# A change to a kernel

A Trainium2 kernel in raw Bass. Each change is traced through the code before it is run; then its result is given, and at the end why.

## The inputs

From the reference program:

~~~python
D_MODEL = 1024
BATCH = 1
SEQ = 512
DEPTH = 1
CHUNK = 64
EPS = 1e-6
SSD_WIDTH = D_MODEL // 2
SSD_HEAD_DIM = 64
SSD_HEADS = SSD_WIDTH // SSD_HEAD_DIM
SSD_GROUPS = 2
SSD_HEADS_PER_GROUP = SSD_HEADS // SSD_GROUPS
SSD_STATE = 128
CONV_WIDTH = 4
SSD_CONV_CH = SSD_WIDTH + 2 * SSD_GROUPS * SSD_STATE
DIFF_WIDTH = D_MODEL - SSD_WIDTH
DIFF_HEADS = 4
DIFF_VDIM = DIFF_WIDTH // DIFF_HEADS
DIFF_QKDIM = DIFF_VDIM // 2
ROPE_DIM = DIFF_QKDIM // 4
ROPE_THETA = 500000.0
Q_BLOCK = 128
QK_COLS = DIFF_HEADS * 2 * DIFF_QKDIM
SPLITS = (SSD_WIDTH,
          SSD_WIDTH + SSD_CONV_CH,
          SSD_WIDTH + SSD_CONV_CH + SSD_HEADS,
          SSD_WIDTH + SSD_CONV_CH + SSD_HEADS + QK_COLS,
          SSD_WIDTH + SSD_CONV_CH + SSD_HEADS + 2 * QK_COLS)
IN_COLS = SPLITS[-1] + DIFF_WIDTH
MIX_WIDTH = SSD_WIDTH + DIFF_WIDTH
PEER_HEADS = 8
N_KEYS = 128
N_EXPERTS = N_KEYS * N_KEYS
PEER_KEY_DIM = 256
PEER_HALF = PEER_KEY_DIM // 2
PEER_TOPK = 16
def setup_inputs(seed: int = 0) -> dict:
    key = jax.random.key(seed)
    ks = jax.random.split(key, 24)
    f32 = jnp.float32
    nrm = lambda k, shape, sc: jax.random.normal(k, shape, f32) * sc
    L = DEPTH
    dt0 = jnp.exp(jax.random.uniform(ks[5], (L, SSD_HEADS), f32) * (math.log(0.1) - math.log(0.001)) + math.log(0.001))
    return {
        'x': nrm(ks[0], (BATCH, SEQ, D_MODEL), 1.0),
        'mix_norm_w': 1.0 + nrm(ks[1], (L, D_MODEL), 0.05),
        'w_in': nrm(ks[2], (L, D_MODEL, IN_COLS), D_MODEL ** -0.5),
        'conv_w': nrm(ks[3], (L, CONV_WIDTH, SSD_CONV_CH), CONV_WIDTH ** -0.5),
        'conv_b': nrm(ks[4], (L, SSD_CONV_CH), 0.02),
        'dt_bias': dt0 + jnp.log(-jnp.expm1(-dt0)),
        'a_log': jnp.log(jax.random.uniform(ks[6], (L, SSD_HEADS), f32, 1.0, 16.0)),
        'd_skip': 1.0 + nrm(ks[7], (L, SSD_HEADS), 0.1),
        'ssd_norm_w': 1.0 + nrm(ks[8], (L, SSD_WIDTH), 0.05),
        'q_norm_w': 1.0 + nrm(ks[9], (L, DIFF_QKDIM), 0.05),
        'k_norm_w': 1.0 + nrm(ks[10], (L, DIFF_QKDIM), 0.05),
        'lambda_q1': nrm(ks[11], (L, DIFF_QKDIM), 0.1),
        'lambda_k1': nrm(ks[12], (L, DIFF_QKDIM), 0.1),
        'lambda_q2': nrm(ks[13], (L, DIFF_QKDIM), 0.1),
        'lambda_k2': nrm(ks[14], (L, DIFF_QKDIM), 0.1),
        'subln_w': 1.0 + nrm(ks[15], (L, DIFF_VDIM), 0.05),
        'w_out': nrm(ks[16], (L, MIX_WIDTH, D_MODEL), MIX_WIDTH ** -0.5),
        'ffn_norm_w': 1.0 + nrm(ks[17], (L, D_MODEL), 0.05),
        'peer_w_q': nrm(ks[18], (L, D_MODEL, PEER_HEADS * PEER_KEY_DIM), D_MODEL ** -0.5),
        'peer_sub_keys': nrm(ks[19], (L, PEER_HEADS, 2, N_KEYS, PEER_HALF), PEER_HALF ** -0.5),
        'peer_u': nrm(ks[20], (L, N_EXPERTS, D_MODEL), D_MODEL ** -0.5),
        'peer_v': nrm(ks[21], (L, N_EXPERTS, D_MODEL), 0.5),
    }
def setup_inputs(seed=0):
    import zlib
    import numpy as np
    out = dict(_drawn_inputs(seed))
    spreads = {}
    factors = {}
    for name, (base, spread) in spreads.items():
        noise = np.random.default_rng([zlib.crc32(name.encode()), seed]).standard_normal(out[name].shape)
        drawn = base * np.exp(spread * noise) if base else spread * noise
        out[name] = __import__('jax').numpy.asarray(drawn.astype(out[name].dtype))
    for name, factor in factors.items():
        out[name] = (out[name] * factor).astype(out[name].dtype)
    return out
~~~

## The kernel

This version passes the check below. Parts that the changes do not touch are left out, as marked.

~~~python
import math
import numpy as np
import concourse.bass as bass
from concourse import mybir
from contextlib import ExitStack
# ... lines 6 to 11 stand in the diff
P = 128
SEQ, DM = 512, 1024
NB = SEQ // P
KC = DM // P
HALF = 512
SSDW, HD, NH, NG, NST = 512, 64, 8, 2, 128
HPG = NH // NG
CONVW, CONVC = 4, 1024
CB = CONVC // P
DH, QKD, VD = 4, 64, 128
# ... lines 22 to 24 left out
PH, TOPK, NKEY, NEXP = 8, 16, 128, 128 * 128
NSLOT = PH * TOPK
NEG = -3.0e38
NHALFW = 4
RING = 5
LAG = 44
MORE = 8
HB = NB // 2
HT = HB * P
UNIT = 2 * TOPK
NUNIT = HB * NSLOT // UNIT
NTOK = 4
# ... lines 37 to 43 stand in the diff
NROW = R_L + 4 * 64
C_ID, C_IOTA, C_TRI, C_COS, C_SIN = 0, 128, 256, 384, 384 + NB * RD
NCONST = C_SIN + NB * RD
V_MIX, V_SSD, V_SUB, V_CW, V_CB = 0, 8, 12, 13, 13 + CB * CONVW
V_FIRST = V_CB + CB
# ... lines 49 to 51 left out
NCAND = sum((end - first) * n for first, end, n in COVER)
FIRST_OF = [sum((min(a, end) - first) * n for first, end, n in COVER if first < a) for a in range(TOPK)]
def bc(ap, axis, n):
    a = ap.unsqueeze(axis)
    shape = list(a.shape)
    shape[axis] = n
    return a.broadcast_to(shape)
# ... lines 59 to 76 left out
def work_order():
    on = lambda names, b: [(n, b) for n in names.split()]
# ... lines 79 to 81 left out
    def rows(m):
        out = []
        while place[0] < len(stream) and (m or stream[place[0]][0] not in ("ru", "rv")):
            item = stream[place[0]]
            m -= item[0] in ("ru", "rv")
            out.append(item)
            place[0] += 1
        return out
# ... lines 90 to 137 left out
    after = {i: many("x", 9 + i, min(10 + i, 16)) for i in range(8)}
# ... lines 139 to 149 left out
    o += on("v", 2) + on("q2", 1) + on("v", 3) + rows(2) + on("S2", 3) + many("qt", 6, 8) + on("S3", 3) + rows(1)
    at_start = many("W", 8, 9) + rows(2)
    first, second, keys, columns = pick(1)
    between = {9: [first], 10: [second], 11: [keys], 12: [columns] + rows(1)}
    after = {}
    for i in range(8, 16):
        after[i] = many("W", i + 1, min(i + 2, 16)) + (between[i] if i in between else rows({8: 3, 13: 1, 14: 3, 15: 0}[i]))
    after[15] = on("T", 2)
    after[15] += rows(2) + on("N n2", 3) + rows(2) + on("R0", 2) + on("T", 3) + rows(4) + on("R0", 3) + rows(5) + on("R1 Q", 2)
    after[15] += rows(4) + on("F", 2) + rows(1) + on("R1 Q", 3) + many("K", 4, 6) + on("F", 3) + on("U", 2) + many("K", 6, 8) + on("U", 3) + many("kc", 6, 8) + rows(7)
    o += second_attention(8, 16, after, at_start)
    o += many("W", 16, 20) + many("K", 8, 10) + pick(2) + rows(7) + many("W", 20, 24) + many("K", 10, 12)
    o += rows(12) + many("W", 24, 28) + many("K", 12, 14) + pick(3) + rows(9) + many("W", 28, 32) + on("gl", 0) + many("K", 14, 16)
    cost = {"r": 4.9, "y": 4.6, "yc": 4.0, "ru": 1.22, "rv": 1.25, "e": 0.0, "hg": 0.0, "H": 0.2, "w": 0.6, "ws": 1.0, "sel": 0.0, "oh": 1.0}
    work = []
    for n in (9, 11, 13, 15):
        for q, item in enumerate(many("r", 4 * (n // 2), 4 * (n // 2) + 4)):
            work += [item] + rows(4 - (n >= 13))
            if (n, q) == (13, 1):
                work += on("ws", 2)
        work += on("y", n) + rows(2) + on("yc", n) + rows(1)
        if n in (11, 15):
            work += on("e", n)
    first, second, keys, columns = pick(4)
    work += [first] + on("sel", 0) + rows(9) + on("oh", 0) + [second] + rows(3) + on("oh", 1) + [keys, columns]
    work += rows(1) + on("ws", 3)
    spent, w = 0.0, 0
    for j in range(FIRSTJ):
        o += on("gl", j) if j else []
        while w < len(work) and spent < 3.44 * (j + 1):
            o.append(work[w])
            spent += cost[work[w][0]]
            w += 1
    o += work[w:]
    g = 0
    for k, j in enumerate(range(FIRSTJ, NKEY)):
        if 0 < g < NGRP - 1:
            o += on("oh", g + 1)
        o += rows(1)
        if k >= 3:
            o += [("gm", n) for n in range(max(0, g - 3), g) if ("gm", n) not in o]
        o += on("gl", j) + on("og", g)
        g += 1
        if k == 2:
            o += on("sel", 1)
        o += on("gw", j - 1)
        o += rows(1 + (k % 4 == 0))
    o += on("gm", NGRP - 1) + on("gw", NKEY - 1)
    first, second, keys, columns = pick(LATE)
    o += rows(2) + [first] + rows(2) + [second] + rows(1) + [keys] + rows(1) + [columns]
    for n in range(LATE + 1, NUNIT):
        first, second, keys, columns = pick(n)
        o += rows(14) + [first] + rows(14) + [second] + rows(12) + [keys] + rows(6) + [columns] + rows(18)
    o += rows(NSLOT * 2 * HB) + many("fin", 0, 2)
    return o
def block_program(nc, x, x_t, w_in, w_dt, w_out, w_q, keys_t, u, u_t, v, rows, ffn_w, cols, consts, out, away, x_kept):
    ctx = ExitStack()
    with ctx:
        def sb(name, shape, dt=F32):
            return ctx.enter_context(nc.sbuf_tensor(name, shape, dt))
        def sem(name):
            return ctx.enter_context(nc.semaphore(name))
        X = sb("X", [P, NB, DM])
# ... lines 213 to 217 left out
        def part(n, name=None):
# ... lines 219 to 223 left out
        XBC = part(CB * (HT + CONVW - 1), "XBC").rearrange("p (c n) -> p c n", c=CB)
# ... lines 225 to 233 left out
        QT = part(DH * HT, "QT").rearrange("p (h n) -> p h n", h=DH)
# ... lines 235 to 253 left out
        SCA1 = part(4 * HALF).rearrange("p (a n) -> p a n", a=4)
# ... lines 255 to 258 left out
        ISELS = SCR[:, 1152:1664].rearrange("p (b j k) -> p b j k", b=HB, j=2)
        CONST = sb("CONST", [P, 2 * P])
        COLS = sb("COLS", [P, NCOLP])
        IDENT = CONST[:, C_ID:C_ID + P]
        IOTA = CONST[:, C_IOTA:C_IOTA + NKEY]
# ... lines 264 to 276 stand in the diff
        TOPV = SMALL[:, 32:64].rearrange("p (j k) -> p j k", j=2)
        MX = sb("MX", [P, 2, 2])
        NMX = sb("NMX", [P, 2, 2])
        SUMS = sb("SUMS", [P, DH * NB, 2])
        RS = sb("RS", [P, 3, DH])
        NSQ = sb("NSQ", [P, NB, NG + DH])
        LAM = sb("LAM", [P, 6])
# ... lines 284 to 288 left out
        WC = sb("WC", [P, 8])
        G = sb("G", [P, NB, NSLOT])
        IDX = sb("IDX", [P, HB, NSLOT], I32)
        H = sb("H", [P, 2, UNIT])
        HG = sb("HG", [P, 2, UNIT])
        KT3 = sb("KT3", [P, 4, HT])
        SQ = KT3[:, :, :].rearrange("p (b a) n -> p b (a n)", b=2)
        SC_BACK = T8[:, 1].rearrange("p c n -> p (c n)").rearrange("p (a n) -> p a n", a=4)
        def pick_space(kind):
            nh = 4 if kind == 2 else 2
            m, place = (KT3[:, :, :].rearrange("p a n -> p (a n)") if kind == 1 else SCR[:, 0:1152]), [0]
            def part(n):
                place[0] += n
                return m[:, place[0] - n:place[0]]
            oh = KT3[:, :, :].rearrange("p a n -> p (a n)") if kind == 2 else part(HALF)
            cand = oh[:, 416:416 + NCAND] if kind == 1 else part(NCAND)
            return (oh, cand, part(64 * (kind < 2)).rearrange("p (j k) -> p j k", j=2),
                    part(nh * TOPK).rearrange("p (h k) -> p h k", k=TOPK),
                    part(nh * TOPK).bitcast(U32).rearrange("p (h k) -> p h k", k=TOPK),
                    part(2 * nh * TOPK).bitcast(U32).rearrange("p (h j k) -> p h j k", j=2, k=TOPK),
                    part(5 * nh * TOPK).bitcast(U32).rearrange("p (j k) -> p j k", j=5),
# ... lines 310 to 316 stand in the diff
        def u_place(j):
            return X[:, j, :] if j in (2, 3) else STREAM[j % NS]
        BANKS = ctx.enter_context(nc.psum_tensor("BANKS", [P, 8, HALF], F32))
        PS = [BANKS[:, i, :] for i in range(8)]
        ld_x = [sem(f"ld_x{i}") for i in range(NB)]
        xw_done, sq_v, f_act = sem("xw_done"), sem("sq_v"), sem("f_act")
        ld_t, ld_cols, diag_ready, scale_full = [sem("ld_t0"), sem("ld_t1")], sem("ld_cols"), sem("diag_ready"), sem("scale_full")
        ld_t_upper, w_first, ld_t_first = sem("ld_t_upper"), sem("w_first"), sem("ld_t_first")
        ld_id, ld_par, ld_fw, ld_keys, ones_set = (sem(n) for n in ("ld_id", "ld_par", "ld_fw", "ld_keys", "ones_set"))
        w_full = [sem(f"w_full{i}") for i in range(NHALFW)]
        sq_done, rs_half, rs_done, y_ready, t_full, t_done = (sem(n) for n in (
            "sq_done", "rs_half", "rs_done", "y_ready", "t_full", "t_done"))
        proj_full, proj_free, fill_full, fill_done, conv_done, xc_done, halo_done = (sem(n) for n in (
            "proj_full", "proj_free", "fill_full", "fill_done", "conv_done", "xc_done", "halo_done"))
        dt_step, dt_act, da_ready = sem("dt_step"), sem("dt_act"), sem("da_ready")
        dab_ready, ssd_in, ssd_in_free, seg_full, seg_ready, seg_exp = (sem(n) for n in (
            "dab_ready", "ssd_in", "ssd_in_free", "seg_full", "seg_ready", "seg_exp"))
        m_ready, xdt_ready, y_full, yoff_full, st_full, y_free, st_ready, y_sq = (sem(n) for n in (
            "m_ready", "xdt_ready", "y_full", "yoff_full", "st_full", "y_free", "st_ready", "y_sq"))
        qk_ready, qk_sq = sem("qk_ready"), sem("qk_sq")
        ut_full, ut_done = sem("ut_full"), sem("ut_done")
        sc_full, mx_ready, exp_done, at_ready, att_full, att_done, pv_full, o_sq = (sem(n) for n in (
            "sc_full", "mx_ready", "exp_done", "at_ready", "att_full", "att_done", "pv_full", "o_sq"))
        yrs_half, yrs_done = sem("yrs_half"), sem("yrs_done")
        res_full, res_free = sem("res_full"), sem("res_free")
        q2_full, q2_done, ks_full, ks_done = (sem(n) for n in ("q2_full", "q2_done", "ks_full", "ks_done"))
        chosen, g_raw, g_exp, idx_ready = (sem(n) for n in ("chosen", "g_raw", "g_exp", "idx_ready"))
        ld_upper = sem("ld_upper")
        t_late, dense_keys, n_half, f_half = sem("t_late"), sem("dense_keys"), sem("n_half"), sem("f_half")
# ... lines 346 to 353 stand in the diff
        x_away, x_back, masked = sem("x_away"), sem("x_back"), sem("masked")
        dve_seq, lam_step, lam_act = sem("dve_seq"), sem("lam_step"), sem("lam_act")
        ORDER = work_order()
        nth = lambda names: {s: i for i, s in enumerate(s for s in ORDER if s[0] in names)}
        JOB = {s: n for s, n in nth(("x", "dt", "acs", "z", "q", "k", "v", "qt")).items()}
        fills = [s for s in JOB if s[0] == "x" and s[1] >= CB]
        JOB = {s: n for n, s in enumerate(s for s in JOB if s not in fills)}
        NORMS, TURNS, ROOTS = nth(("N", "F")), nth(("T",)), nth(("q1", "k1", "N"))
        SQUARES, RES = nth(("qs", "ks")), nth(("R0", "R1"))
        ROWSEQ = nth(("ru", "rv"))
        KW, JS, done = {}, {}, [0, 0]
        for step, i in ORDER:
# ... lines 366 to 378 left out
        POS = {s: i for i, s in enumerate(ORDER)}
        rows_until = lambda step: sum(s[0] in ("ru", "rv") for s in ORDER[:POS[step]])
        FIRST_V = rows_until(("gm", NGRP - 1))
        def spaces():
            in_use = {"K": RING + 3, "ST": RING + 3, "QT": RING + 4, "SEG": RING + 5, "PP": RING + 5, "V": RING + 6}
            def opened(step, name, at, guard, end):
                first = RING + at // DM if name == "XBC" else rows_until(step) + in_use[name] + 1
# ... lines 386 to 426 left out
                    j = at // HT if at // HT < FIRSTJ else FIRSTJ
                    CLOSED[j] = max(CLOSED.get(j, 0), LAST_IN[(RING + m, at)])
        def row_place(s):
            k, _, _, at, _ = PLACES[s]
# ... lines 431 to 438 stand in the diff
            return (t_done, 2 * KC + TURNS[("T", b)] + 1), (t_late, TURNS[("T", b)] + 1)
        def t_count(b):
            return 2 * TURNS[("T", b)]
        v_bank = lambda b: 1 if b == NB - 1 else 2
# ... lines 443 to 460 left out
        def _(sp):
            def load(b):
                sp.dma_start(X[:, b, :], x[b * P:(b + 1) * P, :]).then_inc(ld_x[b], 16)
# ... lines 464 to 480 left out
            sp.dma_start(ROWS, rows).then_inc(ld_par, 16)
            for n, mat in enumerate(tiles):
# ... lines 483 to 490 left out
                if n == 18:
                    sp.wait_ge(yoff_full, NB - 1)
# ... lines 493 to 496 left out
                if n in (22, 23):
                    sp.wait_ge(ut_full, 2 * NB - 2 * (n == 22))
                    part = slice((n - 22) * PH, (n - 21) * PH)
                    sp.dma_start(KEYS[:, part, :], keys_t[:, part, :]).then_inc(ld_keys if n == 22 else ld_upper, 16)
# ... lines 501 to 503 left out
            sp.wait_ge(f_act, 2 * HB)
            sp.dma_start(x_kept, X[:, HB:NB, :].rearrange("p b n -> p (b n)")).then_inc(x_away, 16)
            for j in range(NKEY):
                if j in (2, 3):
                    sp.wait_ge(x_away, 16)
# ... lines 509 to 517 left out
            for j in range(NKEY):
                if j < NS:
                    sp.wait_ge(hd_full, NKEY - (NKEY - 1 - j) % NS)
                else:
                    if j == NS:
                        sp.wait_ge(hd_full, NKEY)
                        sp.wait_ge(sc_away, 16)
                        sp.dma_start(SC_BACK[:, 1:4, :].rearrange("p a n -> p (a n)"), away).then_inc(sc_back, 16)
                    if j == 2 * NS:
                        sp.wait_ge(gb_full, NGRP)
                        sp.wait_ge(x_away, 16)
                        sp.dma_start(X[:, HB:NB, :].rearrange("p b n -> p (b n)"), x_kept).then_inc(x_back, 16)
                    sp.wait_ge(vd_full, j - NS + 1)
                sp.dma_start(STREAM[j % NS], v_j[j]).then_inc(v_in[j % NS], 16)
            def store_block(b):
                sp.wait_ge(used, ROWSEQ[("rv", (b + 1) * NSLOT - 1)] + 1)
                sp.dma_start(out[b * P:(b + 1) * P, :], X[:, b, :]).then_inc(stored, 16)
            def store_half(b, n):
                sp.wait_ge(out_ready, 2 * (b - HB) + n + 1)
                part = slice(n * HALF, (n + 1) * HALF)
                sp.dma_start(out[b * P:(b + 1) * P, part], X[:, b, part]).then_inc(stored, 16)
# ... lines 539 to 542 left out
            sp.wait_ge(stored, 16 * (HB + 2 * HB))
        @block.tensor
        def _(pe):
# ... lines 546 to 551 left out
            def transpose_block(kind, b):
                for c in range(2):
# ... lines 554 to 559 left out
                    if T_BANK(kind, b):
                        pe.wait_ge(exp_done, 16 * (b // 2 + 1))
                        bank = PS[T_BANK(kind, b) + c]
                    elif (kind, b, c) == (1, 2, 0):
                        pe.wait_ge(y_ready, y_count(1, 2))
                        bank = PS[2]
                    elif kind == 1:
                        bank = bank_01(0 if b == 2 else c, *turned(b)[c])
                    else:
                        bank = bank_01(c, ut_done, 2 * b + c + 1)
# ... lines 570 to 719 left out
            for step, i in ORDER:
# ... lines 721 to 733 left out
                elif step == "dt" and i == 0:
                    pe.wait_ge(ld_par, 48)
                    bank = next_bank()
# ... lines 737 to 745 left out
                elif step == "dt":
                    pe.wait_ge(proj_free, drained("dt", 0))
                    bank = next_bank()
# ... lines 749 to 752 left out
                elif step == "acs":
                    pe.wait_ge(da_ready, 1)
                    bank = next_bank()
# ... lines 756 to 770 left out
                elif step == "qt":
                    half, src, b = i // 4, (Q, K)[(i // 2 + i // 4) % 2], i % 2
                    pe.wait_ge(qk_ready, i + 1)
                    bank = next_bank()
# ... lines 775 to 799 left out
                elif step == "K":
# ... lines 801 to 805 left out
                    bank = bank_01(i % 2, ks_done, i + 1)
# ... lines 807 to 813 left out
                elif step == "gl":
                    if i == 0:
                        pe.wait_ge(y_ready, y_count(1, NB - 1))
# ... lines 817 to 820 left out
                    if i >= 4:
                        pe.wait_ge(ge_done, i - 3)
                        if KW[i - 4]:
                            pe.wait_ge(gw_done, WEIGHED[i - 4] + 1)
                    ub = u_place(i).rearrange("p (c i) -> p c i", i=NKEY)
# ... lines 826 to 828 left out
                    last.then_inc(hd_full, 1)
                elif step == "sel":
                    pe.wait_ge(sel_ready, i + 1)
                    for a, src in enumerate((ISELS[:, i, 0, :], ISELS[:, i, 1, :], G[:, HB + i, :])):
                        last = nc.tensor.transpose(PS[4 + 3 * i][:, a * P:(a + 1) * P], src, IDENT)
# ... lines 834 to 850 stand in the diff
                                        STREAM[j % NS][:, n * HALF:(n + 1) * HALF], start=(j == 0),
                                        stop=(j == NKEY - 1), skip_group_check=True)
            def v_products(j, t):
                for n in range(2):
                    last = v_half(j, t, n)
                return last
            pe.wait_ge(gm_done, NGRP - 2)
            pe.wait_ge(gc_done, sum(g < NGRP - 2 for g in COPIED))
# ... lines 859 to 861 left out
            pe.wait_ge(gm_done, NGRP)
            pe.wait_ge(gc_done, len(COPIED))
            for j in range(3):
                v_products(j, 1).then_inc(vd_full, 1)
            pe.wait_ge(ge_done, NKEY)
            pe.wait_ge(gw_done, len(WEIGHED))
# ... lines 868 to 880 left out
        def _(act):
# ... lines 882 to 894 left out
            for b in (2, 3):
                act.wait_ge(ld_x[b], 16)
                nc.scalar.activation(Y[:, b, :], X[:, b, :], ACT.Square, accum_out=SS[:, b:b + 1]).then_inc(sq_done, 1)
# ... lines 898 to 900 left out
            def drain_bank(dst, func=ACT.Copy, view=None, scale=1.0):
# ... lines 902 to 905 left out
                nc.scalar.activation(dst, src, func, scale=scale).then_inc(proj_free, 1)
            for step, i in ORDER:
                if step == "x":
# ... lines 909 to 914 left out
                    else:
                        act.wait_ge(halo_done, 1)
                        act.wait_ge(fill_full, i - CB + 1)
                        nc.scalar.activation(dst, PS[i % 2][:, 0:HT], ACT.Copy).then_inc(fill_done, 1)
                elif step == "cv":
                    act.wait_ge(conv_done, i + 1)
                    nc.scalar.activation(XC[:, i % CB, :], XC[:, i % CB, :], ACT.Silu,
                                         bias=COLS[:, V_CB + i % CB:V_CB + i % CB + 1]).then_inc(xc_done, 1)
                elif step == "dt" and i == 0:
                    drain_bank(DTT, view=lambda t: t[0:NH, :])
                elif step == "dt":
                    drain_bank(DT[:, :, :].rearrange("p b h -> p (b h)"), view=lambda t: t[:, 0:NB * NH])
                    act.wait_ge(dt_step, 1)
                    nc.scalar.activation(DTS[:, 1], DTS[:, 0], ACT.Exp, scale=-1.0).then_inc(dt_act, 1)
                    act.wait_ge(dt_step, 2)
                    nc.scalar.activation(DTS[:, 3], DTS[:, 2], ACT.Ln).then_inc(dt_act, 1)
                    nc.scalar.activation(AH[:, :], ROWS[:, R_ALOG:R_ALOG + NH], ACT.Exp).then_inc(dt_act, 1)
                    act.wait_ge(lam_step, 2)
                    nc.scalar.activation(LAM[:, 2:4], LAM[:, 0:2], ACT.Exp).then_inc(lam_act, 1)
                elif step == "acs":
                    drain_bank(ACS[:, :, :].rearrange("p b h -> p (b h)"), view=lambda t: t[:, 0:NB * 2 * NH])
                elif step == "ea":
                    act.wait_ge(proj_free, drained("acs", 0))
                    nc.scalar.activation(EACS[:, :, :], ACS[:, :, 0:NH], ACT.Exp).then_inc(dt_act, 1)
                    nc.scalar.activation(CD[:, :, :], ACS[:, :, NH:2 * NH], ACT.Exp).then_inc(dt_act, 1)
                    act.wait_ge(dt_step, 3)
                    nc.scalar.activation(DTE[:, :, :], DTE[:, :, :], ACT.Exp).then_inc(dt_act, 1)
# ... lines 942 to 952 left out
                elif step == "S1":
# ... lines 954 to 957 left out
                    nc.scalar.activation(XS, PS[0][:, :], ACT.Copy).then_inc(ssd_in_free, 1)
                    act.wait_ge(ssd_in, 2 * i + 2)
                    nc.scalar.activation(BM, PS[1][:, 0:NG * P], ACT.Copy).then_inc(ssd_in_free, 1)
# ... lines 961 to 982 left out
                elif step == "qt":
                    half, dst, b = i // 4, (QT, KT)[(i // 2 + i // 4) % 2], i % 2
                    at = (b if dst is QT else 2 * half + b) * P
                    drain_bank(dst[:, :, at:at + P], view=lambda t: t[:, :].rearrange("p (h n) -> p h n", n=P),
                               scale=QKD ** -0.5 if dst is QT else 1.0)
                elif step == "m":
# ... lines 989 to 993 left out
                    nc.scalar.activation(maps, CONST[0:64, 0:P].rearrange("p (j n) -> p j n", j=2), ACT.Copy,
                                         scale=0.0, bias=NEG).then_inc(masked, 1)
# ... lines 996 to 1025 left out
                elif step == "T":
                    act.wait_ge(t_full, t_count(i) + 2)
                    for k in range(4):
                        last = nc.scalar.activation(T8[:, i // 2, 4 + k, i % 2 * P:(i % 2 + 1) * P],
                                                    PS[0 if i == 2 else T_BANK(1, i) + 1][:, k * P:(k + 1) * P], ACT.Copy,
                                                    scale=WC[:, 4 + k:5 + k])
# ... lines 1032 to 1037 left out
                elif step == "U":
                    for c in range(2):
# ... lines 1040 to 1043 left out
                        else:
                            for k in range(4):
                                w = V_FFN + 4 * c + k
                                last = nc.scalar.activation(T8[:, 1, 4 * c + k, i % 2 * P:(i % 2 + 1) * P],
                                                            PS[T_BANK(2, i) + c][:, k * P:(k + 1) * P], ACT.Copy,
                                                            scale=COLS[:, w:w + 1])
                        last.then_inc(ut_done, 1)
                elif step == "F":
                    act.wait_ge(rs_half, 3 + i)
                    nc.scalar.activation(SS[:, i:i + 1], SS[:, i:i + 1], ACT.Sqrt).then_inc(rs_done, 1)
                    if i >= HB:
                        act.wait_ge(rs_done, 3 + i)
                        for c in range(2):
                            part = slice(c * HALF, (c + 1) * HALF)
                            nc.scalar.activation(Y[:, i, part], X[:, i, part], ACT.Copy, scale=SS[:, i:i + 1])\
                                .then_inc(f_act, 1)
                elif step == "W":
# ... lines 1061 to 1065 left out
                    nc.scalar.activation(Q2[:, q_at(i // (2 * PH), i % (2 * PH)), :], PS[w_bank(i)][:, 0:HT], ACT.Copy).then_inc(q2_done, 1)
# ... lines 1067 to 1078 left out
                elif step == "gl":
                    act.wait_ge(hd_full, i + 1)
                    n, bank = KW[i], PS[(i + 2) % 4]
                    if i < FIRSTJ and i in CLOSED:
                        act.wait_ge(used, CLOSED[i] + 1)
                    if n:
                        last = nc.scalar.activation(bank[:, 0:n], bank[:, 0:n], ACT.Gelu)
                    if n < HT:
                        last = nc.scalar.activation(HBUF[:, i, n:HT], bank[:, n:HT], ACT.Gelu)
                    last.then_inc(ge_done, 1)
                elif step == "gm" and JS[i] < NKEY:
                    if i == 0:
# ... lines 1091 to 1126 stand in the diff
                nc.scalar.dma_start(out[(NB - 1) * P:NB * P, part], X[:, NB - 1, part]).then_inc(stored, 16)
        @block.vector
        def _(dve):
            seq = [0]
            def link(ins):
# ... lines 1132 to 1134 left out
            tt, ts, stt = nc.vector.tensor_tensor, nc.vector.tensor_scalar, nc.vector.scalar_tensor_tensor
# ... lines 1136 to 1138 left out
            def evacuate_transposes(b):
                dve.wait_ge(t_full, t_count(b) + 1)
                src = PS[2 if b == 2 else T_BANK(1, b)][:, :].rearrange("p (i n) -> p i n", n=P)
                tt(T8[:, b // 2, 0:4, b % 2 * P:(b % 2 + 1) * P], src, bc(WC[:, 0:4], 2, P), ALU.mult).then_inc(t_done, 1)
# ... lines 1143 to 1146 left out
            for c in (0, 4):
                if c:
                    dve.wait_ge(ld_t_upper, 16)
                part = T8[:, 0, c:c + 4, :]
# ... lines 1151 to 1154 left out
            for half in range(2):
# ... lines 1156 to 1165 left out
                if half:
                    for b in range(2):
                        ts(DIAG[:, b, :], IDENT, SS[:, 2 + b:3 + b], None, ALU.mult).then_inc(diag_ready, 1)
# ... lines 1169 to 1185 left out
            stt(DTS[:, 0], dt, -1.0, dt, ALU.mult, ALU.max).then_inc(dt_step, 1)
            dve.wait_ge(dt_act, 1)
            ts(DTS[:, 2], DTS[:, 1], 1.0, None, ALU.add).then_inc(dt_step, 1)
# ... lines 1189 to 1197 left out
            stt(DA[:, :, :], DT[:, :, :], -1.0, bc(AH[:, :], 1, NB), ALU.mult, ALU.mult).then_inc(da_ready, 1)
# ... lines 1199 to 1251 left out
            def ssd_first(b):
# ... lines 1253 to 1255 left out
                tt(CBM[:, :, :], PS[1][:, NG * P:2 * NG * P].rearrange("p (g n) -> p g n", n=P),
                   bc(TRI, 1, NG), ALU.mult).then_inc(ssd_in_free, 1)
                dve.wait_ge(ssd_in_free, 3 * b + 3)
                tt(hd3(XDT), hd3(XS), bc(DT[:, b, :], 2, HD), ALU.mult).then_inc(xdt_ready, 1)
                dve.wait_ge(xdt_ready, 2 * b + 1)
                if b < NB - 1:
                    dve.wait_ge(dt_act, 6)
                    tt(hd3(XDTE), hd3(XDT), bc(DTE[:, b, :], 2, HD), ALU.mult).then_inc(xdt_ready, 1)
            def ssd_weighted(b):
                for g in range(NG):
                    dve.wait_ge(seg_exp, NG * b + g + 1)
                    m = SEG[:, g, :].rearrange("p (h n) -> p h n", n=P)
                    tt(m, m, bc(CBM[:, g, :], 1, HPG), ALU.mult).then_inc(m_ready, 1)
# ... lines 1269 to 1308 left out
            def choose(b, h):
                n = b * (PH // 2) + h // 2
                _, CAND, _, TOPS, POS, TOPI, _, _ = pick_space(kind_of(n))
# ... lines 1312 to 1325 left out
            def choice_space(n):
                b, q = n // 4, n % 4
                OH, _, ISELU, TOPS, POS, TOPI, PAB, STEP = pick_space(kind_of(n))
# ... lines 1329 to 1331 left out
                oh = OH.rearrange("p (k c) -> p k c", c=TOPK)
                o4 = OH.rearrange("p (h k c) -> p h k c", h=nh, c=TOPK)
                return b, q, nh, to, isel, oh, o4, TOPS, POS, TOPI, PAB, STEP
            def rows_of_choice(n):
                b, q, nh, to, isel, oh, o4, TOPS, POS, TOPI, PAB, STEP = choice_space(n)
# ... lines 1337 to 1353 left out
            def columns_of_choice(n):
                b, q, nh, to, isel, oh, o4, TOPS, POS, TOPI, PAB, STEP = choice_space(n)
                link(tt(oh, bc(IOTA[:, 0:TOPK], 1, nh * TOPK), bc(PAB[:, 4, :], 2, TOPK), ALU.is_equal))
                link(tt(o4, o4, bc(TOPI[:, :, 1, :], 2, TOPK), ALU.mult))
                last = nc.vector.reduce_sum(isel[:, 1, :], oh, AXX)
                if b >= HB:
                    last.then_inc(dense_keys, 1)
                    dve.wait_ge(dense_keys, DENSE[("y", n)] + 1)
                else:
                    link(last)
                    stt(IDX[:, b, q * UNIT:(q + 1) * UNIT], isel[:, 0, :], float(NKEY), isel[:, 1, :],
                        ALU.mult, ALU.add).then_inc(idx_ready, 1)
            def softmax_of(g, n, at):
                g3 = g.rearrange("p (h k) -> p h k", k=TOPK)
# ... lines 1368 to 1386 stand in the diff
                    convolve(i)
                elif step == "hl":
                    dve.wait_ge(conv_done, CB)
                    nc.vector.tensor_copy(XBC[:, :, 0:CONVW - 1], XBC[:, :, HT:HT + CONVW - 1]).then_inc(halo_done, 1)
                    dve.wait_ge(halo_done, 1)
                elif step == "ea":
                    dve.wait_ge(proj_free, drained("acs", 0))
                    tt(DTE[:, :, :], ACS[:, :, NH:2 * NH], ACS[:, :, 0:NH], ALU.subtract).then_inc(dt_step, 1)
# ... lines 1395 to 1455 left out
                elif step == "F":
# ... lines 1457 to 1462 left out
                    for c, signal in enumerate((f_half, y_ready)):
                        part = slice(c * HALF, (c + 1) * HALF)
# ... lines 1465 to 1472 left out
                elif step == "ws":
                    dve.wait_ge(g_exp, EXPS[("e", 4 * i + 3)] + 1)
                    softmax_of(G[:, i, :], PH, 8).then_inc(sel_ready, 1)
                    dve.wait_ge(sel_ready, i - HB + 1)
                elif step in ("ru", "rv"):
# ... lines 1478 to 1484 left out
                    else:
                        xb = X[:, n // 4, :]
                        if i:
                            dve.wait_ge(used, ROWSEQ[("rv", i - 1)] + 1)
                        stt(xb, row, HG[:, n % 2, i % UNIT:i % UNIT + 1], xb, ALU.mult, ALU.add).then_inc(used, 1)
                elif step == "H":
                    dve.wait_ge(used, ROWSEQ[("ru", (i + 1) * UNIT - 1)] + 1)
                    nc.vector.tensor_copy(HG[:, i % 2, :], H[:, i % 2, :]).then_inc(h_ready, 1)
                elif step == "w":
                    g = G[:, i // 4, i % 4 * UNIT:(i % 4 + 1) * UNIT]
                    dve.wait_ge(g_exp, EXPS[("e", i)] + 1)
                    link(softmax_of(g, 2, 24))
                    dve.wait_ge(gelu_done, i + 1)
# ... lines 1498 to 1508 stand in the diff
                    tt(HBUF[:, i, 0:KW[i]], HBUF[:, i, 0:KW[i]], PS[(i + 2) % 4][:, 0:KW[i]], ALU.mult).then_inc(gw_done, 1)
                elif step == "fin":
                    dve.wait_ge(x_back, 16)
                    for n in range(2):
                        dve.wait_ge(acc_full, 2 * i + n + 1)
                        xb = X[:, HB + i, n * HALF:(n + 1) * HALF]
# ... lines 1515 to 1532 left out
def kernel(**inputs):
# ... lines 1534 to 1537 left out
    rows = np.concatenate([vec(n) for n in ("dt_bias", "a_log", "d_skip", "q_norm_w", "k_norm_w",
# ... lines 1539 to 1573 left out
~~~

## The check

Each version is built for the chip and then run in the instruction-level simulator with its race detector on. The run must end, and the outputs must be finite and agree with the reference within bounds. A version can fail by a data race, a semaphore race, a deadlock, NaN or inf, wrong values, a read of memory that it has not written, or a refusal by the build. The simulator fills memory that was never written with NaN and refuses most reads of bytes that still belong to an earlier tile.

## Change 1, to the kernel above

~~~diff
--- before.py
+++ after.py
@@ -6,6 +6,7 @@
 F32 = mybir.dt.float32
 I32 = mybir.dt.int32
 U32 = mybir.dt.uint32
+BF16 = mybir.dt.bfloat16
 ALU = mybir.AluOpType
 ACT = mybir.ActivationFunctionType
 AXX = mybir.AxisListType.X
@@ -37,7 +38,7 @@
 NGRP = HT // NTOK
 FIRSTJ = 64
 LATE = 5
-ACT_FROM = 0, 0
+HIGH = 0xFFFF0000
 COL_Z, COL_XBC, COL_DT, COL_Q, COL_K, COL_V = 0, 512, 1536, 1544, 2056, 2568
 IN_TILES = (COL_XBC, COL_XBC + 512, COL_Z, COL_Q, COL_K, COL_V)
 R_DTB, R_ALOG, R_D, R_QN, R_KN, R_L = 0, 8, 16, 24, 88, 152
@@ -264,13 +265,11 @@
         TRI = TRIC[:, 0:P]
         COS, SIN = TRIC[:, P:P + NB * RD], TRIC[:, P + NB * RD:P + 2 * NB * RD]
         SS = sb("SS", [P, 8 * NB])
-        DT = sb("DT", [P, NB, NH])
-        DTS = sb("DTS", [P, 6, NB * NH])
-        DA = sb("DA", [P, NB, NH])
-        ACS = sb("ACS", [P, NB, 2 * NH])
-        EACS = sb("EACS", [P, NB, NH])
-        DTE = sb("DTE", [P, NB, NH])
-        CD = sb("CD", [P, NB, NH])
+        STEPS = sb("STEPS", [P, 4 * NKEY])
+        ONEHOT_J = STEPS[:, :].bitcast(BF16).rearrange("p (q j t) -> p q j t", q=2, t=NTOK)
+        DTS = STEPS[:, 0:6 * NB * NH].rearrange("p (m n) -> p m n", m=6)
+        ACS = STEPS[:, 192:256].rearrange("p (b n) -> p b n", b=NB)
+        DT, DA, EACS, DTE, CD = (STEPS[:, 256 + 32 * m:288 + 32 * m].rearrange("p (b n) -> p b n", b=NB) for m in range(5))
         AH = sb("AH", [P, NH])
         UV = sb("UV", [P, RING, DM])
         SMALL = sb("SMALL", [P, 64])
@@ -310,7 +309,13 @@
                     part(nh * TOPK).rearrange("p (h k) -> p h k", k=TOPK))
         KEYS_A = Q2F[:, 0:PH * NKEY].rearrange("p (a n) -> p a n", n=NKEY)
         KEYS = Y[:, HB:NB, :].rearrange("p b (a n) -> p (b a) n", n=NKEY)
-        ONEHOT = X[:, HB:NB, :].rearrange("p q (a i k) -> p q a i k", a=2, i=NTOK)
+        ONEHOT_I = X[:, HB:NB, 0:2 * NKEY].bitcast(BF16).rearrange("p q (i t) -> p q i t", t=NTOK)
+        UPPER = X[:, HB:NB, 2 * NKEY:6 * NKEY].rearrange("p q (t j) -> p q t j", t=NTOK)
+        HALVES = X[:, HB:NB, 2 * NKEY:6 * NKEY].bitcast(BF16).rearrange("p q (t j w) -> p q t j w", t=NTOK, w=2)
+        LOWER = X[:, HB:NB, 6 * NKEY:8 * NKEY].bitcast(BF16).rearrange("p q (t j) -> p q t j", t=NTOK)
+        KIJ = KT3[:, 0, :].bitcast(BF16).rearrange("p (a t) -> p a t", a=2)
+        WUPPER, WLOWER = KT3[:, 1, :], KT3[:, 2, :]
+        IOTAS = KT3[:, 3, :].bitcast(BF16).rearrange("p (i t) -> p i t", t=NTOK)
         STREAM = [T8[:, 0, 0:4, :].rearrange("p c n -> p (c n)"), T8[:, 0, 4:8, :].rearrange("p c n -> p (c n)"),
                   Y[:, HB, :], Y[:, HB + 1, :]]
         NS = len(STREAM)
@@ -346,8 +351,9 @@
         used, h_ready, gelu_done = sem("used"), sem("h_ready"), sem("gelu_done")
         row_in = [sem(f"row_in{i}") for i in range(RING + MORE)]
         sel_ready, selt_full, selt_done = sem("sel_ready"), sem("selt_full"), sem("selt_done")
-        oh_i, oh_abs, oh_ja, gb_full, gm_done, gc_done, gw_done = (sem(n) for n in (
-            "oh_i", "oh_abs", "oh_ja", "gb_full", "gm_done", "gc_done", "gw_done"))
+        oh_i, oh_j, oh_w, gb_full, gm_done, gc_done, gw_done = (sem(n) for n in (
+            "oh_i", "oh_j", "oh_w", "gb_full", "gm_done", "gc_done", "gw_done"))
+        split_step, split_done = sem("split_step"), sem("split_done")
         u_in, v_in = [sem(f"u_in{i}") for i in range(NS)], [sem(f"v_in{i}") for i in range(NS)]
         hd_full, ge_done, vd_full, acc_full = sem("hd_full"), sem("ge_done"), sem("vd_full"), sem("acc_full")
         out_ready, stored, sc_away, sc_back = (sem(n) for n in ("out_ready", "stored", "sc_away", "sc_back"))
@@ -431,8 +437,6 @@
             return UV[:, k, :] if k < RING else BIG[:, at:at + DM]
         def q_at(half, hj):
             return hj if half else PH + hj % PH
-        def abs_count(g):
-            return sum(NTOK - ACT_FROM[i % 2] for i in range(g))
         def y_count(kind, b):
             return 1 + NORMS[("NF"[kind - 1], b)]
         def turned(b):
@@ -834,17 +838,19 @@
                     last.then_inc(selt_full, 1)
                 elif step == "og":
                     pe.wait_ge(oh_i, i + 1)
-                    pe.wait_ge(oh_ja, i + 1)
+                    pe.wait_ge(oh_w, i + 1)
                     if i in (0, 3):
-                        pe.wait_ge(selt_done, 4 if i else 2)
+                        pe.wait_ge(selt_done, 2 if i else 1)
+                        pe.wait_ge(split_done, 2 if i else 1)
                     if i >= 4:
                         pe.wait_ge(gm_done, i - 3)
                         if i - 4 in COPIED:
                             pe.wait_ge(gc_done, COPIED[i - 4] + 1)
-                    bank = PS[4 + i % 4][:, :].rearrange("p (j t) -> p j t", t=NTOK)
                     for k in range(NTOK):
-                        last = nc.tensor.matmul(bank[:, :, k], ONEHOT[:, i % 2, 0, k, :], ONEHOT[:, i % 2, 1, k, :],
-                                                start=True, stop=True)
+                        pieces = HALVES[:, i % 2, k, :, 1], HALVES[:, i % 2, k, :, 0], LOWER[:, i % 2, k, :]
+                        for m, piece in enumerate(pieces):
+                            last = nc.tensor.matmul(PS[4 + i % 4][:, k * P:(k + 1) * P], ONEHOT_I[:, i % 2, :, k], piece,
+                                                    start=(m == 0), stop=(m == 2))
                     last.then_inc(gb_full, 1)
             def v_half(j, t, n):
                 return nc.tensor.matmul(PS[4 + 2 * t + n][:, :], HBUF[:, j, t * P:(t + 1) * P],
@@ -1091,36 +1097,33 @@
                         act.wait_ge(chosen, 2 * PH + 2 * LATE)
                         act.wait_ge(sc_away, 16)
                         act.wait_ge(idx_ready, LATE)
-                        act.wait_ge(selt_done, 2 * HB)
+                        act.wait_ge(selt_done, HB)
                         act.wait_ge(used, CLOSED[FIRSTJ] + 1)
                     act.wait_ge(gm_done, i + 1)
                     nc.scalar.activation(HBUF[:, JS[i]:NKEY, i * NTOK:(i + 1) * NTOK],
-                                         PS[4 + i % 4].rearrange("p (j t) -> p j t", t=NTOK)[:, JS[i]:NKEY, :],
+                                         PS[4 + i % 4].rearrange("p (t j) -> p j t", t=NTOK)[:, JS[i]:NKEY, :],
                                          ACT.Copy).then_inc(gc_done, 1)
                 elif step == "sel":
                     act.wait_ge(selt_full, i + 1)
                     act.wait_ge(dense_keys, len(DENSE))
-                    nc.scalar.activation(KT3[:, 0:3, i * P:(i + 1) * P],
-                                         PS[4 + 3 * i][:, 0:3 * P].rearrange("p (a n) -> p a n", a=3), ACT.Copy)\
+                    nc.scalar.activation(KIJ[:, :, i * P:(i + 1) * P],
+                                         PS[4 + 3 * i][:, 0:2 * P].rearrange("p (a n) -> p a n", a=2), ACT.Copy)\
                         .then_inc(selt_done, 1)
-                    nc.scalar.activation(KT3[:, 3, i * P:(i + 1) * P], PS[4 + 3 * i][:, 2 * P:3 * P], ACT.Copy,
-                                         scale=-1.0).then_inc(selt_done, 1)
                 elif step == "oh":
+                    if i % (NGRP // HB) == 0:
+                        act.wait_ge(split_done, 2 if i else 1)
                     if i == 0:
-                        act.wait_ge(selt_done, 2)
                         act.wait_ge(x_away, 16)
                     elif i >= 2:
                         act.wait_ge(gb_full, i - 1)
-                    for k in range(ACT_FROM[i % 2], NTOK):
+                    act.wait_ge(oh_j, i + 1)
+                    for k in range(NTOK):
                         t = i * NTOK + k
-                        nc.scalar.activation(ONEHOT[:, i % 2, 1, k, :], IOTA, ACT.Abs, bias=KT3[:, 1, t:t + 1],
-                                             scale=-1.0).then_inc(oh_abs, 1)
-                    for k in range(ACT_FROM[i % 2], NTOK):
-                        t = i * NTOK + k
-                        act.wait_ge(oh_abs, abs_count(i) + k - ACT_FROM[i % 2] + 1)
-                        last = nc.scalar.activation(ONEHOT[:, i % 2, 1, k, :], ONEHOT[:, i % 2, 1, k, :], ACT.Relu,
-                                                    bias=KT3[:, 2, t:t + 1], scale=KT3[:, 3, t:t + 1])
-                    last.then_inc(oh_ja, 1)
+                        nc.scalar.activation(UPPER[:, i % 2, k, :], ONEHOT_J[:, i % 2, :, k], ACT.Copy,
+                                             scale=WUPPER[:, t:t + 1])
+                        last = nc.scalar.activation(LOWER[:, i % 2, k, :], ONEHOT_J[:, i % 2, :, k], ACT.Copy,
+                                                    scale=WLOWER[:, t:t + 1])
+                    last.then_inc(oh_w, 1)
             for n in range(2):
                 act.wait_ge(out_ready, 3 + n)
                 part = slice(n * HALF, (n + 1) * HALF)
@@ -1368,19 +1371,37 @@
                 link(nc.vector.reduce_sum(SMALL[:, at:at + n], g3, AXX))
                 link(nc.vector.reciprocal(SMALL[:, at:at + n], SMALL[:, at:at + n]))
                 return tt(g3, g3, bc(SMALL[:, at:at + n], 2, TOPK), ALU.mult)
+            def split_weights(i):
+                dve.wait_ge(selt_full, i + 1)
+                if i == 0:
+                    nc.vector.tensor_copy(IOTAS, bc(IOTA, 2, NTOK))
+                part = slice(i * P, (i + 1) * P)
+                w, rest = PS[4 + 3 * i][:, 2 * P:3 * P], PS[4 + 3 * i][:, 3 * P:4 * P]
+                upper, lower = WUPPER[:, part], WLOWER[:, part]
+                ts(upper.bitcast(U32), w.bitcast(U32), HIGH, None, ALU.bitwise_and).then_inc(split_step, 1)
+                dve.wait_ge(split_step, 5 * i + 1)
+                tt(lower, w, upper, ALU.subtract).then_inc(split_step, 1)
+                dve.wait_ge(split_step, 5 * i + 2)
+                ts(rest.bitcast(U32), lower.bitcast(U32), HIGH, None, ALU.bitwise_and).then_inc(split_step, 1)
+                dve.wait_ge(split_step, 5 * i + 3)
+                tt(lower, lower, rest, ALU.subtract).then_inc(split_step, 1)
+                dve.wait_ge(split_step, 5 * i + 4)
+                ts(rest.bitcast(U32), rest.bitcast(U32), 16, None, ALU.logical_shift_right).then_inc(split_step, 1)
+                dve.wait_ge(split_step, 5 * i + 5)
+                tt(upper.bitcast(U32), upper.bitcast(U32), rest.bitcast(U32), ALU.bitwise_or).then_inc(split_done, 1)
+                dve.wait_ge(split_done, i + 1)
             def onehots(g):
+                if g % (NGRP // HB) == 0:
+                    dve.wait_ge(selt_done, 2 if g else 1)
+                if g == 0:
+                    dve.wait_ge(x_away, 16)
+                if g >= 2:
+                    dve.wait_ge(oh_w, g - 1)
+                part = slice(g * NTOK, (g + 1) * NTOK)
+                tt(ONEHOT_J[:, g % 2, :, :], IOTAS, bc(KIJ[:, 1, part], 1, NKEY), ALU.is_equal).then_inc(oh_j, 1)
                 if g >= 2:
                     dve.wait_ge(gb_full, g - 1)
-                if g % (NGRP // HB) == 0:
-                    dve.wait_ge(selt_done, 4 if g else 2)
-                if g == 0:
-                    dve.wait_ge(x_away, 16)
-                t0 = g * NTOK
-                for k in range(ACT_FROM[g % 2]):
-                    ts(ONEHOT[:, g % 2, 1, k, :], IOTA, KT3[:, 1, t0 + k:t0 + k + 1], KT3[:, 2, t0 + k:t0 + k + 1],
-                       ALU.is_equal, ALU.mult)
-                tt(ONEHOT[:, g % 2, 0, :, :], bc(IOTA, 1, NTOK), bc(KT3[:, 0, t0:t0 + NTOK], 2, NKEY),
-                   ALU.is_equal).then_inc(oh_i, 1)
+                tt(ONEHOT_I[:, g % 2, :, :], IOTAS, bc(KIJ[:, 0, part], 1, NKEY), ALU.is_equal).then_inc(oh_i, 1)
             for step, i in ORDER:
                 b = i // DH
                 if step == "cv":
@@ -1498,11 +1519,13 @@
                     link(tt(HG[:, i % 2, :], g, HG[:, i % 2, :], ALU.mult))
                 elif step == "oh":
                     onehots(i)
+                elif step == "sel":
+                    split_weights(i)
                 elif step == "gm":
                     dve.wait_ge(gb_full, i + 1)
                     dve.wait_ge(ge_done, JS[i])
                     hb = HBUF[:, 0:JS[i], i * NTOK:(i + 1) * NTOK]
-                    tt(hb, hb, PS[4 + i % 4].rearrange("p (j t) -> p j t", t=NTOK)[:, 0:JS[i], :], ALU.mult)\
+                    tt(hb, hb, PS[4 + i % 4].rearrange("p (t j) -> p j t", t=NTOK)[:, 0:JS[i], :], ALU.mult)\
                         .then_inc(gm_done, 1)
                 elif step == "gw" and KW[i]:
                     dve.wait_ge(ge_done, i + 1)
~~~

### Trace

1. The diff, hunk by hunk.
 - Imports and constants: `BF16` and `HIGH = 0xFFFF0000` arrive; `ACT_FROM` leaves.
 - Seven small tensors become views of `STEPS [P, 512]`, which also holds `ONEHOT_J`.
 - `ONEHOT` in `X[:, HB:NB]` becomes `ONEHOT_I`, `UPPER`/`HALVES` and `LOWER`. `KT3` rows become `KIJ`, `WUPPER`, `WLOWER`, `IOTAS`.
 - Semaphores `oh_j`, `oh_w`, `split_step`, `split_done` replace `oh_abs`, `oh_ja`.
 - Tensor queue, `og`: three bf16 matmuls per token; bank layout becomes (t j).
 - Scalar queue, `gm`, `sel`, `oh`: one `selt_done` per `sel`; weights scaled onto `ONEHOT_J`.
 - Vector queue: new `split_weights`, new `onehots`, a `sel` branch, a new `gm` view.

2. Shapes. `STEPS` is 512 words. `DTS` takes 0:192, `ACS` 192:256, and the five others 256:416. As bf16 it is 1024 = 2·128·4. Each X row gives 256 words to `ONEHOT_I` (512 bf16 = 128·4), 512 to `UPPER` and 256 to `LOWER` (512 bf16), so 1024 in all. `KIJ` is 512 bf16 = 2·256, and `IOTAS` is 128·4. Everything fits. SBUF growth is 2048 against 1664 bytes, so the sum is skipped.

3. Is `STEPS` free when `ONEHOT_J` is first written? The recurrence steps precede `sel 0` in ORDER. The Vector write at `oh 0` waits `selt_done` 1, raised by the Scalar queue after its own decay reads. The remaining readers are Vector itself, or the Tensor queue, whose `selt_full` was waited on. The order holds on the printed lines.

4. Is X rows 2 and 3 still holding u tiles? The Scalar queue passes `gl 3` with `act.wait_ge(hd_full, i + 1)` before `sel 0` and `oh 0`. Vector follows through `selt_done`, and both wait `x_away` 16. The restore waits `gb_full` NGRP, after the last one-hot matmul.

5. Semaphore counts. NGRP = 64 and NGRP // HB = 32. `split_step` has five increments per call: waits 1..5 for i = 0 and 6..10 for i = 1, one incrementer, each met only by the instruction before. `split_done` ends at 2. `selt_done` ends at 2 = HB, matching `act.wait_ge(selt_done, HB)`.
 For g = 0, `oh_j` reaches 1, the Scalar queue answers `oh_w` 1, and `og 0` waits both `oh_i` 1 and `oh_w` 1. For g = 2, Vector waits `oh_w` 1 and then `gb_full` 1. At g = 32 both queues wait for the second split. At g = 63, `oh_w` 62 and `gb_full` 62 come from groups 0..61. No cycle appears: each wait names an earlier step in ORDER. `sel 1` follows `og 2`, and `og 3` waits `split_done` 2.

6. Arithmetic. `upper` is w cut to its top 16 bits; w − upper is exact; `rest` is the next bf16 piece; `lower − rest` holds at most eight bits. The word `upper | rest >> 16` multiplied by 1.0 in fp32 keeps its bits, and by 0.0 gives zero. `HALVES[..., 1]` is the high half and `HALVES[..., 0]` the middle one. Three matmuls, `start=(m == 0)`, sum the pieces in fp32. Token k's `start` clears the bank's written bits, but tokens before k are complete and the data stay. The (t j) views agree in `og` and both `gm` branches. Indices up to 127 are exact in bf16. Values come out right.

7. Operand rules in `split_weights`. Each two-tensor instruction has at most one PSUM input (`w` or `rest`). PSUM writes to `rest` are 4-byte. The Trainium skill's page on scalar operands says bit-vector immediates are raw 32-bit patterns, so `HIGH` is meaningful. How the builder encodes that integer is not printed.

8. Is `IOTAS` read too early? The copy carries no increment. Vector issues six more instructions, each waited for, and then `wait_ge(split_done, 1)`. The engine is a strict FIFO, so the copy lies behind completed later work before the first `ONEHOT_J`. Earlier KT3 work on Vector ends with the `dense_keys` wait. The Scalar `sel` still waits `dense_keys`. That closes.

9. Who touches the `sel` bank? `sel i` transposes three pieces into `PS[4 + 3 * i]`: bank 4, then bank 7, and signals `selt_full`. The Scalar queue does `act.wait_ge(selt_full, i + 1)` and then reads `PS[4 + 3 * i][:, 0:2 * P]`. Vector now does `dve.wait_ge(selt_full, i + 1)` and then reads columns 256:384, and writes and rereads 384:512 of the same bank. Does anything order the two engines? Scalar's `selt_done` is first waited on by Vector in `onehots`, after the split. Vector's `split_done` is first waited on by Scalar in its `oh`, after its copy. Inside `sel` neither waits for the other.

10. Do disjoint columns excuse it? The Trainium skill's PSUM page says two engines on one bank and quadrant at once raise a collision, even with disjoint columns and even read against read; ScalarE against VectorE is named as measured. All 128 partitions are used, so every quadrant is shared. At i = 0 the `IOTAS` copy delays Vector by one instruction, which is a delay and not an order. At i = 1 there is no such copy: once `selt_full` is 2, Vector's `bitwise_and` on bank 7 and Scalar's copy from bank 7 can start together, with five more Vector accesses behind.

11. Contrast inside the kernel: in `gm`, Scalar waits `gm_done` i + 1 before reading the other columns of the bank Vector just read. The `T` evacuations print different banks for the two engines. The old `sel` had only Scalar on its bank, so the sharing is new.

12. Remaining places. `og 0` and `og 3` wait both `selt_done` and `split_done`, so the matmul does not collide with either. The `UPPER`/`LOWER` overwrite waits `gb_full` i − 1. Uses of removed names in omitted lines cannot be seen.

13. Weighing. Counts, layouts and arithmetic hold. The one fault met is the unordered Scalar and Vector access to banks 4 and 7 after `selt_full`: first possible at `sel 0`, most exposed at `sel 1`. Whether the check reports it depends on its watching banks and not only bytes. The forecast is a bank conflict, with considerable room for a pass if only byte overlap counts.

Verdict before the run: it fails with a data race (chance of passing: 42 in 100).

### Result

The version failed with a data race.

~~~text
PsumBankConflict: PSUM bank conflict (core 0): Activation READ(BANKS) and the earlier DVE READ(BANKS) both use PSUM bank 4, partitions 0-31, and nothing orders them: the earlier instruction is DVE instruction #1139 and engine Activation is only synchronized with DVE instructions through #1117.
Prior Instruction I-9019 : DVE TensorScalarPtr out=[dt.uint32@KT3_set+256:[[1024, 128], [1, 128]]] in=[dt.uint32@BANKS_set+2304:[[4096, 128], [1, 128]], 4294901760] op0=AluOpType.bitwise_and reverse0=False op1=AluOpType.bypass reverse1=False apply_transpose=False is_tensor_scalar_addr=False is_scalar_tensor_tensor=False is_tensor_tensor_scan=False negate_second_output=False  update:S[split_step]++1
Current Instruction I-5918 : ACT Activation wait:S[dense_keys]>=4 out=[dt.bfloat16@KT3_set:[[2048, 128], [256, 2], [1, 128]]] in=[dt.float32@BANKS_set+2048:[[4096, 128], [1, 256]], 0, 1, 0] func=ActivationFunctionType.Copy  update:S[selt_done]++1
~~~

## Trying a fix

Step 9 found it: in bank 4, DVE's `bitwise_and` read (#1139) and Activation's `sel` copy share only `selt_full`; Activation knows DVE through #1117. The split must follow the copy. Waiting on `selt_done` supplies that and implies `selt_full`; the same line mends bank 7.

~~~diff
--- before.py
+++ after.py
@@ -1373,5 +1373,5 @@
                 return tt(g3, g3, bc(SMALL[:, at:at + n], 2, TOPK), ALU.mult)
             def split_weights(i):
-                dve.wait_ge(selt_full, i + 1)
+                dve.wait_ge(selt_done, i + 1)
                 if i == 0:
                     nc.vector.tensor_copy(IOTAS, bc(IOTA, 2, NTOK))
~~~

Each `sel` copy raises `selt_done` once, so counts 1 and 2 put all Vector accesses to banks 4 and 7 behind the Scalar copy. The Scalar queue waits for `split_done` only in the later `oh`, so no cycle shows. The new risk is an omitted Scalar wait before `sel` that needs later Vector work; a second fault behind the first is also possible. Both seem less likely than a pass. Chance of passing: 86 in 100.

The patched version passed the check.

The pass confirms that one wait closes the conflict and leaves no fault that the check sees (simulator only, not a chip). It cures it: the program's order changes. "The split must follow the copy" is too strong: Scalar's copy waiting for `split_done` would also separate the two. Given up is the overlap of the copy with the split, including the `IOTAS` copy, which touches no PSUM bank.

## Why change 1 failed

The deciding rule is on the Trainium skill's PSUM page: ScalarE and VectorE on one bank and quadrant at once raise an error, two reads included, with wrong data. By that page the two would collide on a chip whenever they overlap in time. Before the change, on the printed lines, only Scalar waited for `selt_full` and read the transposes of `sel` from their bank, and Vector's first use of the result waited for `selt_done`.

The trace in hindsight. The forecast was right, and steps 9 and 10 decided it. The result settles step 13's doubt, "Whether the check reports it depends on its watching banks": it reports banks, even for two reads, and at `sel 0`, the first place that step 13 named.

Two details in step 5 are false. One is "At g = 32 both queues wait for the second split": Vector's `onehots` waits for `selt_done` 2 there; of the two, only Scalar waits for `split_done` 2 at that step, since Vector waited for it at the end of its own split. The other is "each wait names an earlier step in ORDER": Scalar's `act.wait_ge(oh_j, i + 1)` names Vector's work in the same `oh`, which itself waits only for earlier steps. No verdict hangs on either.

Step 3 partly rests on left-out recurrence steps, so its "The order holds on the printed lines" claims more than those lines show. The patched version's pass showed no second fault.

To carry over. When a change lets a second engine read or write a PSUM bank that one engine used to evacuate, in the same quadrant, check that waits order the two engines' accesses, directly or through another engine; a wait of both on the producer's semaphore does not order them against each other, and disjoint columns or read against read do not excuse it.
